# A change to a kernel

A Trainium2 kernel in raw Bass. Each change is traced through the code before it is run; then its result is given, and at the end why.

## The inputs

From the reference program:

~~~python
D_MODEL = 1024
BATCH = 1
SEQ = 256
DEPTH = 1
CTX_LEN = 256
GRID_W = 64
N_HEADS = 8
HEAD_DIM = 64
D_ATTN = N_HEADS * 2 * HEAD_DIM
D_HYENA = D_MODEL
SHORT_CONV = 3
FILTER_EMB = 33
FILTER_ORDER = 64
DECAY_TARGET = 1e-2
FAST_DECAY_PCT = 0.3
SLOW_DECAY_PCT = 1.5
D_FF = 2816
ROPE_THETA = 10000.0
Q_BLOCK = 128
N_MOD = 9
N_PROJ = 3 * D_HYENA + 3 * D_ATTN + 2 * D_MODEL
SPLITS = (3 * D_HYENA, 3 * D_HYENA + D_ATTN, 3 * D_HYENA + 2 * D_ATTN, 3 * D_HYENA + 3 * D_ATTN)
EPS = 1e-6
RWKV_HEAD = 64
RWKV_HEADS = 8
RWKV_DIM = RWKV_HEADS * RWKV_HEAD
W_LORA = 64
A_LORA = 64
G_LORA = 128
DECAY_SCALE = math.exp(-0.5)
LNX_EPS = 64e-5
ATT_HEADS = 8
ATT_KV_HEADS = 2
ATT_HEAD = 64
ATT_DIM = ATT_HEADS * ATT_HEAD
KV_DIM = ATT_KV_HEADS * ATT_HEAD
WINDOW = 128
BLOCK = 128
NEG_INF = -1e30
N_EXPERTS = 16
CAPACITY_FACTOR = 2
EXPERT_FF = 1024
NORM_EPS = 1e-6
RWKV_COLS = 3 * RWKV_DIM + G_LORA + 2 * W_LORA + 2 * A_LORA
_drawn_inputs = setup_inputs
def setup_inputs(seed=0):
    out = dict(first_inputs(seed))
    for name, value in second_inputs(seed + 1).items():
        if name != "x":
            out[name + "_2"] = value
    return out
def setup_inputs(seed=0):
    import zlib
    import numpy as np
    out = dict(_drawn_inputs(seed))
    spreads = {}
    factors = {'norm_g': 3.218,
     'hy_conv_b': 47.46,
     'filt_b1': 5.152,
     'filt_b2': 4.894,
     'filt_b3': 3.166,
     'filt_freq': 8.0,
     'lambda_q1': 5.025,
     'lambda_k1': 7.134,
     'subln_g': 92.349,
     'w_up_f_2': 3.54,
     'w_up_b_2': 3.886,
     'k_k_2': 200.0,
     'ln_x_b_2': 7.825,
     'attn_sink_2': 14.864,
     'a_up_f_2': 2.703,
     'a_up_b_2': 2.935,
     'k_a_2': 3.783,
     'ln_x_w_2': 2.955}
    for name, (base, spread) in spreads.items():
        noise = np.random.default_rng([zlib.crc32(name.encode()), seed]).standard_normal(out[name].shape)
        drawn = base * np.exp(spread * noise) if base else spread * noise
        out[name] = jnp.asarray(drawn.astype(out[name].dtype))
    for name, factor in factors.items():
        out[name] = (out[name] * factor).astype(out[name].dtype)
    return out
~~~

## The kernel

This version passes the check below. Parts that the changes do not touch are left out, as marked.

~~~python
import math
import numpy as np
import concourse.bass as bass
from concourse import mybir
from contextlib import ExitStack
P = 128
D = 1024
T = 256
KD = D // P
D_FF = 2816
FT = D_FF // P
N_MOD = 9
# ... lines 13 to 65 left out
STAGES = [("mlp", {5: 3}), ("lam", {5: 1}), ("ada_head", {7: 2, 6: 2}), ("w4", _rot(8)), ("kdft", _rot(10)),
# ... lines 67 to 105 left out
LONE = 2
# ... lines 107 to 240 left out
def lay_out(inp):
# ... lines 242 to 309 left out
    out = {"ada_head": ada, "ada_rest": ada_rest, "cond_wide": cond_wide, "dense": dense, "experts": experts, "experts_ring": experts_ring, "tokens": tokens, "cond": cond, "cols": cc, "filt": filt,
# ... lines 311 to 313 left out
_ARRAYS = ["ada_head", "ada_rest", "cond_wide", "dense", "experts", "experts_ring", "tokens", "cond", "cols", "filt", "w4", "lora", "router", "zT", "decay", "Fk", "Falt",
           "Fhalf", "rope", "small", "headbc", "masks"]
def build(nc, dram, out_dram):
# ... lines 317 to 320 left out
    mult, add, sub, mx_op, mn_op = ALU.mult, ALU.add, ALU.subtract, ALU.max, ALU.min
    ds = bass.ds
    ctx = ExitStack()
    with ctx:
# ... lines 325 to 331 left out
        def page(at, words, a=None):
            lo = int(at * PAGE)
            v = arena[:, lo:lo + words]
            return v if a is None else v.rearrange("p (n a) -> p n a", a=a)
# ... lines 336 to 351 left out
        sil = sb("sil", [P, 2 * 512])
        sq = sb("sq", [P, 2 * 512])
        ex_late = [[page(5, D), page(5.5, D)], [page(6, D), page(6.5, D)], [page(4.5, D), sil[:, :]],
                   [page(8, D), page(8.5, D)], [page(10.5, D), sq[:, :]], [page(7, D), page(7.5, D)]]
# ... lines 356 to 377 left out
        sil_v = sil[:, :].rearrange("p (s n) -> p s n", n=512)
        sq_v = sq[:, :].rearrange("p (s n) -> p s n", n=512)
# ... lines 380 to 395 left out
        out_s1, out_s2, out_s4 = ([v_.rearrange("p (k n) -> p k n", n=P) for v_ in pair] for pair in (
            (page(19.75, 512), sil[:, 0:512]), (page(13.75, 512), sil[:, 512:1024]), (fh[:, 0:512], fh[:, 512:1024])))
# ... lines 398 to 410 left out
        kv_s1, kv_s2, kv_s4 = ([v_.rearrange("p (k n) -> p k n", n=P) for v_ in pair] for pair in (
            (page(12, 512), sq[:, 0:512]), (page(12.25, 512), sq[:, 512:1024]), (page(12.5, 512), rstd[:, :])))
# ... lines 413 to 513 left out
        qa = sil[:, :].rearrange("p (n a) -> p n a", a=256)
        ka = sq[:, 512:768]
        va = sq[:, 768:1024].rearrange("p (n a) -> p n a", a=128)
# ... lines 517 to 537 left out
        state_v = sq[:, 0:512].rearrange("p (d j n) -> p d j n", d=2, n=64)
        scl = sb("scl", [P, 8])
        raw = sil[:, 0:512]
        rt = sil[:, 512:1024]
# ... lines 542 to 572 left out
        xsum_ready = sem("xsum_ready")
        xsum_used = sem("xsum_used")
        xacc_ready = sem("xacc_ready")
# ... lines 576 to 612 left out
        z_scaled = sem("z_scaled")
        u_ready = sem("u_ready")
        hyena_ready = sem("hyena_ready")
        y_ready = sem("y_ready")
        nm_ready = sem("nm_ready")
        p_ready = sem("p_ready")
        osq_ready = sem("osq_ready")
        hr_ready = sem("hr_ready")
        mix_ready = sem("mix_ready")
        turned = sem("turned")
        gate_done = sem("gate_done")
        ex_half = sem("ex_half")
        us_scaled = sem("us_scaled")
        act_us = sem("act_us")
        kkr_ready = sem("kkr_ready")
        kksq_ready = sem("kksq_ready")
        ss_ready = sem("ss_ready")
        nrm_ready = sem("nrm_ready")
        logs_ready = sem("logs_ready")
        exps_ready = sem("exps_ready")
        kd_scaled = sem("kd_scaled")
        kd_ready = sem("kd_ready")
        keys_ready = sem("keys_ready")
        rk_step = sem("rk_step")
        am_zero = sem("am_zero")
        x_init = sem("x_init")
        x_first = sem("x_first")
        xt_ready = sem("xt_ready")
        nl_ready = sem("nl_ready")
        ad_ready = sem("ad_ready")
        gsq_ready = sem("gsq_ready")
        g_ready = sem("g_ready")
        gates_ready = sem("gates_ready")
        yr_ready = sem("yr_ready")
        aexp = sem("aexp")
        slot_ready = sem("slot_ready")
        oh_ready = sem("oh_ready")
        out_ready = sem("out_ready")
        out_stored = sem("out_stored")
        x_moved = sem("x_moved")
        fin_scaled = sem("fin_scaled")
        fin_diag = sem("fin_diag")
        out_pool = sem("out_pool")
        block = ctx.enter_context(nc.Block())
        assert FILLS["inv0"][4] == 13 + FT // 2 + KD + 5
        def norm_fill(r):
            return r + (FT // 2 if r else 0) + (KD + 5 if r >= 5 else 0) + (2 * (N_LEV - 1) if r >= 13 else 0)
        def sums(r):
            if r in OUT_SUMS:
                return osum_ready, osum_used, OUT_SUMS[r]
# ... lines 663 to 669 stand in the diff
            if n > T:
                return rstd[:, 0:n]
            return (sd if r in OUT_SUMS else rstd)[:, T:T + n]
        RESID = (3, 4, 7, 0)
        def take(pe, stage, b, k):
            v = FILLS[stage][b] + k
            if not (isinstance(v, int) and v == 0):
                pe.wait_ge(evac[b], v)
        def got(eng, stage, b, k):
            eng.wait_ge(full[b], FILLS[stage][b] + k + 1)
        def evacuated(eng, stage, b, k):
            eng.wait_ge(evac[b], FILLS[stage][b] + k + 1)
        class Steps:
            def __init__(self, eng, s):
                self.eng, self.s, self.n = eng, s, 0
            def do(self, ins):
                self.n += 1
                ins.then_inc(self.s, 1)
            def settle(self):
                self.eng.wait_ge(self.s, self.n)
        class Stream:
            def __init__(self, eng, loaded, started, slots, n):
                self.eng, self.loaded, self.started, self.slots, self.n = eng, loaded, started, slots, n
                self.slab, self.at, self.turn = 0, 0, 0
            def block(self):
                first = self.at == 0
                if first:
                    s = self.slab % self.n
                    self.eng.wait_ge(self.loaded[s], 16 * (self.slab // self.n + 1) + self.turn)
                blk_ap = self.slots[self.slab % self.n][:, self.at, :]
                self.at = (self.at + 1) % 16
                if self.at == 0:
                    self.slab += 1
                return blk_ap, first
            def whole(self, slots):
                assert self.at == 0
                s = self.slab % self.n
                self.eng.wait_ge(self.loaded[s], 16 * (self.slab // self.n + 1) + self.turn)
                self.slab += 1
                return slots[s]
            def next_slab(self):
                self.slab += 1
                self.at = 0
            def loop(self, i, per):
                assert self.at == 0 and per % self.n == 0
                self.turn = i * (16 * per // self.n)
            def end_loop(self, per, turns):
                self.turn = 0
                self.slab += per * (turns - 1)
        def kv_blocks(n):
# ... lines 720 to 726 left out
        def _(sp):
# ... lines 728 to 730 left out
            for j in range(KD):
                sp.dma_start(head_flat[j], dram["ada_head"][j]).then_inc(head_in[j], 16)
# ... lines 733 to 776 left out
                    sp.wait_ge(slab_started, m + 2)
                else:
                    got(sp, "wout", 3, 3)
                expert(EX_RING - RING + m % RING)
            expert_late(3)
            sp.wait_ge(full[4], norm_fill(14) + 1)
            expert_late(4)
            sp.wait_ge(x_moved, 2)
            expert_late(5)
            for n in range(2):
                sp.wait_ge(ex_half, 1)
                sp.dma_start(ex_next[n], dram["experts"][EX_RING + EX_LATE + n]).then_inc(ex_next_in[n], 16)
            def step(j, weights, used):
                sp.wait_ge(ex_started, used)
                sp.dma_start(ex_step[j], weights).then_inc(ex_step_in[j], 16)
            for j, used in enumerate((3, 4, 5, 7)):
                step(j, dram["experts_ring"][j], GROUP * used)
            rounds = (EX_STEPS - 1) // 4 - 1
            with sp.Fori(1, 1 + rounds) as i:
                for j in range(4):
                    step(j, dram["experts_ring"][ds(i * 4 + j, 1), :, :].rearrange("s p n -> (s p) n"),
                         i * (4 * GROUP) + GROUP * (4 + j))
            step(0, dram["experts_ring"][EX_STEPS - 2], GROUP * (EX_STEPS + 2))
            sp.wait_ge(ex_started, GROUP * (EX_STEPS + 3))
            for n, (lo, hi) in enumerate(((0, 4), (4, 6), (6, 7), (7, 8))):
                o = slice(lo * D, hi * D)
                sp.dma_start(ex_step[1][:, o], dram["experts_ring"][EX_STEPS - 1][:, o])\
                    .then_inc(ex_last_in[n - 1] if n else ex_step_in[1], 16)
            for n, q_ in enumerate((1, 2, 0, 3)):
                if q_:
                    sp.wait_ge(out_ready, q_)
                else:
                    sp.wait_ge(out_pool, 1)
                sp.dma_start(out_dram[:, 512 * q_:512 * q_ + 512], page(6 + q_ / 4, 512)).then_inc(out_stored, 16)
            sp.wait_ge(out_stored, 64)
        @block.gpsimd
        def _(pool):
            nc.gpsimd.memset(cond_s[:, :], 0.0).then_inc(zeros_set, 1)
            nc.gpsimd.memset(eps[:, 0:1], EPS).then_inc(zeros_set, 1)
            nc.gpsimd.memset(eps[:, 1:2], LNX_EPS).then_inc(zeros_set, 1)
            nc.gpsimd.memset(fh[:, 0:T], 0.0).then_inc(zeros_set, 1)
            def sum_squares(r, n, terms=KD):
                _, _, at = sums(r)
                acc = sum_slot(r, n)
                for j in range(1, terms):
                    pool.wait_ge(xsum_ready, KD * at + j + 1)
                    if j > 1:
                        pool.wait_ge(xsum_used, 7 * at + j)
                    ins = nc.gpsimd.tensor_tensor(acc, square_slot(r, 0, n) if j == 1 else acc, square_slot(r, j, n), add)
                    if j < KD - 1:
# ... lines 827 to 833 stand in the diff
            pool.wait_ge(ws_ready, 1)
            nc.gpsimd.tensor_tensor(in_s2[0], in_s1[0], w[:, 0:4, :], sub).then_inc(ws_ready, 1)
            nc.gpsimd.tensor_tensor(w[:, 8:12, :], w[:, 0:4, :], w[:, 8:12, :], sub).then_inc(ws_ready, 1)
            pool.wait_ge(ws_ready, 2)
            nc.gpsimd.tensor_tensor(in_s4[0], w[:, 4:8, :], in_s2[0], sub).then_inc(ws_ready, 1)
            sum_squares(2, T)
            sum_squares(4, T)
            for k in range(4):
                pool.wait_ge(h_ready, 2 * KD + k + 1)
                ins = nc.gpsimd.tensor_tensor(kv_t1[:, k, :], kv_t3[:, k, :], h1[:, k, 0:T], sub)
            ins.then_inc(ht_ready, 1)
            for k in range(4):
                pool.wait_ge(h_ready, 2 * KD + 4 + k + 1)
                ins = nc.gpsimd.tensor_tensor(kv_t3[:, k, :], h1[:, 4 + k, T:2 * T], kv_t3[:, k, :], sub)
            ins.then_inc(ht_ready, 1)
            pool.wait_ge(ht_ready, 7)
            for k in range(4):
                ins = nc.gpsimd.tensor_tensor(kv_t2[:, k, :], h1[:, 4 + k, T:2 * T], kv_t1[:, k, :], sub)
            ins.then_inc(ht_ready, 1)
            pool.wait_ge(ht_ready, 9)
            for k in range(4):
                ins = nc.gpsimd.tensor_tensor(kv_t4[:, k, :], h1[:, 4 + k, 0:T], kv_t2[:, k, :], sub)
            ins.then_inc(ht_ready, 1)
            for n in range(8):
                slab, s, made = SLAB0["k"] + n, n % 2, 4 * (FT + OUT_SUMMED) + 4 * n
                w0, w1, w2, w3 = kv_blocks(n)
                pool.wait_ge(slab_loaded[slab % RING], 16 * (slab // RING + 1))
                if n > 1:
                    pool.wait_ge(ws_used, FT + OUT_SUMMED + n - 1)
                nc.gpsimd.tensor_tensor(kv_s1[s], w2, w3, add).then_inc(ws_ready, 1)
                pool.wait_ge(ws_ready, made + 1)
                nc.gpsimd.tensor_tensor(kv_s2[s], kv_s1[s], w0, sub).then_inc(ws_ready, 1)
                nc.gpsimd.tensor_tensor(w2, w0, w2, sub).then_inc(ws_ready, 1)
                pool.wait_ge(ws_ready, made + 2)
                nc.gpsimd.tensor_tensor(kv_s4[s], w1, kv_s2[s], sub).then_inc(ws_ready, 1)
            got(pool, "ut", 5, 1)
            got(pool, "ut", 6, 1)
            t1, t2, t3, t4 = (gate_tok[:, 4 * n:4 * n + 4, :] for n in range(4))
            first, second = slice(0, P), slice(P, T)
            nc.gpsimd.tensor_tensor(t1, h1[:, 0:4, second], h1[:, 0:4, first], sub).then_inc(tt_ready, 1)
            nc.gpsimd.tensor_tensor(t3, h1[:, 4:8, second], h1[:, 0:4, second], sub).then_inc(tt_ready, 1)
            pool.wait_ge(tt_ready, 1)
            nc.gpsimd.tensor_tensor(t2, h1[:, 4:8, second], t1, sub).then_inc(tt_ready, 1)
            pool.wait_ge(tt_ready, 3)
            nc.gpsimd.tensor_tensor(t4, h1[:, 4:8, first], t2, sub).then_inc(tt_ready, 1)
            sum_squares(6, P)
            sum_squares(8, P)
            for n in range(END_POOLED):
                (t1, t2, t3, t4), (a1, a2, b1, b2), last = end_tokens(n)
                pool.wait_ge(sv_hid, SEVENS - FT + last + 1)
# ... lines 884 to 889 left out
            sum_squares(10, P)
            sum_squares(12, P, KD - LONE)
# ... lines 892 to 948 left out
            sum_squares(13, P, KD - 1)
            sum_squares(14, P, KD - 1)
# ... lines 951 to 955 left out
        def _(pe):
# ... lines 957 to 977 left out
            def stat_of_sum(r, n):
                pe.wait_ge(oacc_ready if r in OUT_SUMS else xacc_ready, sums(r)[2] + 1)
                if r:
                    pe.wait_ge(evac[4], norm_fill(r))
                mm(ps[4][:, 0:n], lhsT=ones, rhs=sum_slot(r, n), start=True, stop=True).then_inc(full[4], 1)
            def stat_of_sum_and_squares(r, n):
                ready, used, at = sums(r)
                pe.wait_ge(used, 7 * at + KD - LONE)
                pe.wait_ge(evac[4], norm_fill(r))
                mm(ps[4][:, 0:n], lhsT=ones, rhs=sum_slot(r, n), start=True, stop=False)
                for j in range(KD - LONE, KD):
# ... lines 989 to 998 left out
            def ada_sums(stage, k, kp):
                if kp == 0:
                    take(pe, stage, 7, k)
                pe.wait_ge(head_in[4 * k + kp], 16)
                slab = head_flat[4 * k + kp]
                for q_ in range(4):
                    half, par = q_ // 2, q_ % 2
                    ins = mm(ps[7][32 * q_:32 * q_ + 32, :], lhsT=cond_v[:, 2 * kp + par, :],
                             rhs=slab[:, par * D + half * 512:par * D + half * 512 + 512],
                             start=kp == 0, stop=kp == KD // 2 - 1)
                if kp == KD // 2 - 1:
                    ins.then_inc(full[7], 1)
# ... lines 1011 to 1019 left out
                if n == 0:
                    mm(ps[5][0:64, 0:T], lhsT=filt[0:33, 0:64], rhs=zT[0:33, :], start=True, stop=True)\
                        .then_inc(full[5], 1)
                else:
                    pe.wait_ge(sin_ready, n)
                    rows = 64 * n
                    mm(ps[5][0:rows, 0:T], lhsT=filt[:, 64 * n:64 * n + rows], rhs=fh[0:64, 0:T], start=True, stop=True)\
                        .then_inc(full[5], 1)
            def keep_busy(n):
                mm(ps[3][:, 0:n], lhsT=ones, rhs=small[:, 0:n], start=True, stop=True)
            pe.wait_ge(filters_in, 32)
            sine_layer(0)
            pe.wait_ge(consts_in, 16)
            keep_busy(480)
            sine_layer(1)
            keep_busy(480)
            keep_busy(240)
            sine_layer(2)
            pe.wait_ge(cond_ready, 1)
            ada_sums("ada_head", 0, 0)
            pe.wait_ge(consts_in, 16)
            pe.wait_ge(prod_ready, 1)
            take(pe, "lam", 5, 0)
            mm(ps[5][:, 0:2], lhsT=ones[0:64, :], rhs=tiny[0:64, 0:2], start=True, stop=True).then_inc(full[5], 1)
            keep_busy(480)
            pe.wait_ge(w4_ready, 2)
            pe.wait_ge(sin_ready, 3)
            for n in range(8):
                half, tt, part = n // 4, n // 2 % 2, n % 2
                rows = (P, 64)[tt]
                take(pe, "w4", n % 4, half)
                mm(ps[n % 4][:, :], lhsT=fh[0:rows, tt * P:tt * P + P], rhs=w4_parts[part][0:rows, half * 512:half * 512 + 512],
                   start=True, stop=True).then_inc(full[n % 4], 1)
                if n == 3:
                    ada_sums("ada_head", 0, 1)
            for kp in range(2, KD // 2):
                ada_sums("ada_head", 0, kp)
            def filter_spectrum(tiles_):
                for n in tiles_:
                    half, part = n // 5, n % 5
                    for b in range(4):
                        evacuated(pe, "w4", b, half)
                    take(pe, "kdft", n % 4, n // 4)
                    for kt in range(2):
                        lhs = Falt[:, kt, :] if part == 4 else Fk[:, kt, part * P:part * P + P]
                        src = h_dif if part in (2, 3) else h_sum
                        ins = mm(ps[n % 4][:, :], lhsT=lhs, rhs=src[:, kt, half * 512:half * 512 + 512],
                                 start=kt == 0, stop=kt == 1)
                    ins.then_inc(full[n % 4], 1)
            pe.wait_ge(spectra_in, 32)
# ... lines 1070 to 1084 stand in the diff
                    ins = mm(ps[7][:, T + ct:T + ct + 1], lhsT=k_abs[:, ct, :], rhs=ones[:, 0:1], start=True, stop=True)
                ins.then_inc(full[7], 1)
            def part(b, o, lhs, rhs, started=None):
                for k in range(4):
                    ins = mm(ps[b][:, o:o + T], lhsT=lhs(k), rhs=rhs(k), start=k == 0, stop=k == 3)
                    if k == 0 and started is not None:
                        ins.then_inc(started, 1)
                return ins
            def in_plain(at, started=True):
                slot = st.slab % RING
                w, a = ring[slot], SETS[at[1] % 2][0]
                pe.wait_ge(slab_loaded[slot], 16 * (st.slab // RING + 1) + st.turn)
                st.slab += 1
                take(pe, "ffn1_in", a, set_count(at, 1))
                head = at[0] is None and at[1] == 0
                if head:
                    pe.wait_ge(h_ready, 4)
                part(a, 0, lambda k: w[:, k, :], lambda k: h1[:, k, 0:T], slab_started if started else None)
                if head:
                    pe.wait_ge(h_ready, 8)
                part(a, T, lambda k: w[:, 4 + k, :], lambda k: h1[:, 4 + k, 0:T]).then_inc(full[a], 1)
                return w
            def in_summed(at, w, started=False, last=None):
                s, (_, b, c_, d) = at[1] % 2, SETS[at[1] % 2]
                pe.wait_ge(ht_ready, 6)
                pe.wait_ge(ws_ready, pair_count(at, 4, 2))
                take(pe, "ffn1_in", b, set_count(at, 1))
                part(b, 0, lambda k: in_s2[s][:, k, :], lambda k: in_t2[k // 2][:, k % 2, :], slab_started if started else None)
                part(b, T, lambda k: in_s1[s][:, k, :], lambda k: in_t1[:, k, :]).then_inc(full[b], 1)
                pe.wait_ge(ws_ready, pair_count(at, 4, 4))
                take(pe, "ffn1_in", c_, set_count(at, 1))
                part(c_, 0, lambda k: in_s4[s][:, k, :], lambda k: h1[:, 4 + k, T:2 * T])
                part(c_, T, lambda k: w[:, 8 + k, :], lambda k: h1[:, k, T:2 * T]).then_inc(full[c_], 1)
                take(pe, "ffn1_in", d, set_count(at, 1))
                ins = part(d, 0, lambda k: w[:, 12 + k, :], lambda k: in_t4[:, k, :], ws_used)
                if last is None:
                    ins.then_inc(full[d], 1)
                else:
                    last()
            def ffn1_in():
                held = [in_plain((None, q_), q_ == 0) for q_ in range(2)]
                in_summed((None, 0), held[0])
                in_summed((None, 1), held[1], True, kernel_norm)
                with pe.Fori(0, IN_TURNS) as i:
                    st.loop(i, 4)
                    for q_ in range(4):
                        in_summed((i, q_), in_plain((i, q_)))
                st.end_loop(4, IN_TURNS)
            def small_part(b, o, lhs, rhs, started=None):
                for k in range(4):
# ... lines 1135 to 1833 left out
            def stat_column(r):
# ... lines 1835 to 1837 left out
                mm(ps[4][:, 0:1], lhsT=sum_slot(r, P), rhs=ones[:, 0:1], start=True, stop=False)
# ... lines 1839 to 1978 left out
            def group_product(banks, kp, lhs, i, step):
                slab = step_slabs(i, step)
                for par in range(2):
                    for half in range(2):
                        for e in range(GROUP):
                            ins = mm(ps[banks[half]][32 * e:32 * e + 32, :], lhsT=lhs[:, 2 * kp + par, CAP * e:CAP * e + CAP],
                                     rhs=slab[e][par][:, half * 512:half * 512 + 512],
                                     start=kp == 0 and par == 0, stop=kp == KD // 2 - 1 and par == 1)
# ... lines 1987 to 1990 left out
                        if kp == KD // 2 - 1 and par == 1:
                            ins.then_inc(full[banks[half]], 1)
            def group(i, last=False, first=False):
                take(pe, "moe", 5, i * 3)
                take(pe, "moe", 6, i * 3)
                for kp in range(KD // 2):
                    if first and kp == 2:
# ... lines 1998 to 2000 left out
                    if kp > 0:
                        group_product((1, 2), kp, xg, i, 2 * kp)
                    if first and kp == 1:
                        first_gather(0, 4, KD)
                    group_product((5, 6), kp, xg, i, 2 * kp + 1)
# ... lines 2006 to 2021 left out
                if last:
# ... lines 2023 to 2027 left out
                    def column_sums(q_):
                        pe.wait_ge(xsum_ready, KD * len(X_SUMS) + q_ + 1)
                        for dt in (2 * q_, 2 * q_ + 1):
                            for tt in range(2):
                                o = dt % 4 * T + tt * P
                                ins = mm(ps[5 + tt][:, 0:1], lhsT=sq[:, o:o + P], rhs=ones[:, 0:1], start=dt == 0, stop=dt == KD - 1)
                        return ins
                    for q_ in range(3):
                        last_down(q_)
                        if q_ == 2:
                            last_down(3, 0, 4)
                        evacuated(pe, "moe", *last_fill(q_))
                        scatter(q_).then_inc(full[RESID[q_]], 1)
                        if q_ < 2:
                            column_sums(q_).then_inc(xsum_used, 1)
                    last_down(3, 4)
                    column_sums(2)
                    evacuated(pe, "moe", *last_fill(3))
                    scatter(3).then_inc(full[RESID[3]], 1)
                    ins = column_sums(3)
                    ins.then_inc(full[5], 1)
                    take(pe, "moe", 1, 2 * N_GROUPS + 1)
                    take(pe, "moe", 2, 3 * N_GROUPS + 1)
                    pe.wait_ge(fin_diag, 2)
                    for b in (1, 2):
                        mm(ps[b][:, 0:T], lhsT=ones, rhs=rstd_diag.rearrange("p t n -> p (t n)"), start=True, stop=True).then_inc(full[b], 1)
                    return
                evacuated(pe, "moe", 2, i * 3 + 1)
                take(pe, "moe", 1, i * 2 + 1)
                take(pe, "moe", 2, i * 3 + 2)
                for kp in range(KD // 2):
                    if kp % 2 == 0:
                        evacuated(pe, "moe", 5 + kp // 2, i * 3 + 1)
                    group_product((1, 2), kp, hidT, i, 8 + kp)
                gather("moe", i * 3 + 2, i + 1)
                for half in range(2):
                    evacuated(pe, "moe", *((1, i * 2 + 1), (2, i * 3 + 2))[half])
                    scatter(2 * half)
                    scatter(2 * half + 1)
            def gate_start(i):
                take(pe, "moe", 1, i * 2)
                take(pe, "moe", 2, i * 3)
                group_product((1, 2), 0, xg, i, 0)
            evacuated(pe, "gather0", 1, 0)
            gate_start(0)
            group(0, first=True)
            with pe.Fori(1, N_GROUPS - 1) as i:
                evacuated(pe, "moe", 5, i * 3 - 1)
                gate_start(i)
                group(i)
            evacuated(pe, "moe", 5, 3 * N_GROUPS - 4)
            gate_start(N_GROUPS - 1)
            group(N_GROUPS - 1, last=True)
        @block.scalar
        def _(act):
            A = nc.scalar.activation
            act.dma_start(filt, dram["filt"]).then_inc(filters_in, 16)
            act.dma_start(zT, dram["zT"]).then_inc(filters_in, 16)
            act.dma_start(w4, dram["w4"]).then_inc(w4_in, 16)
            act.dma_start(page(13, 2048), dram["decay"]).then_inc(decay_in, 16)
# ... lines 2088 to 2094 stand in the diff
                elif BEFORE[r] in OUT_SUMS:
                    act.wait_ge(oacc_ready, at)
                elif BEFORE[r] is not None:
                    act.wait_ge(full[4], norm_fill(BEFORE[r]) + 1)
                A(square_slot(r, j, n), src, ACT.Square).then_inc(ready, 1)
            def root(r, n):
                act.wait_ge(full[4], norm_fill(r) + 1)
                A(sd[:, 0:n], ps[4][:, 0:n], ACT.Sqrt, bias=eps[:, 0:1], scale=1.0 / D).then_inc(evac[4], 1)
            act.wait_ge(cols_in, 32)
            act.wait_ge(zeros_set, 1)
            A(cond_v[:, :, 0:2], cond[:, :].rearrange("p (k r) -> p k r", r=2), ACT.Silu).then_inc(cond_ready, 1)
            for n in range(3):
                act.wait_ge(arg_ready, n + 1)
                if n == 0:
                    act.wait_ge(zeros_set, 4)
                ins = A(fh[0:64, 0:T], fh[0:64, T:2 * T], ACT.Sin)
                if n == 2:
                    ins = A(fh[64:128, 0:1], fh[64:128, T:T + 1], ACT.Sin, scale=-1.0)
                ins.then_inc(sin_ready, 1)
            act.wait_ge(tokens_in, 16)
            for j in range(KD):
                square(0, j, X[:, j, :], 512)
            def filter_spectrum(tiles_):
                for n in tiles_:
                    half, part = n // 5, n % 5
                    got(act, "kdft", n % 4, n // 4)
                    A(Kspec[:, part, half * 512:half * 512 + 512], ps[n % 4][:, :], ACT.Copy,
                      scale=nobwd0 if part == 2 else 1.0).then_inc(evac[n % 4], 1)
# ... lines 2123 to 2131 stand in the diff
            act.dma_start(router[:, :], dram["router"]).then_inc(router_in, 16)
            def early_gate(q_, b):
                got(act, "ffn2_in", b, 0)
                A(sil_v[:, q_ % 2, 0:T], ps[b][:, 0:T], ACT.Silu).then_inc(evac[b], 1)
            def seven_copy(at):
                s, a = at[1] % 2, TWO_SETS[at[1] % 2][0]
                got(act, "ffn2_seven", a, set_use(at))
                act.wait_ge(sv_base, nth(at, 1, -1))
                A(sv_p1[s][:, 0, :], ps[a][:, 0:P], ACT.Copy).then_inc(sv_copied, 1)
            def seven_gates(at):
                v = sv_sum[at[1] % 2][:, 0, :, :]
                act.wait_ge(sv_third, nth(at, 1, 1))
                A(v, v, ACT.Silu).then_inc(sv_silu, 1)
            def in_copy(at):
                s, a = at[1] % 2, SETS[at[1] % 2][0]
                got(act, "ffn1_in", a, set_count(at, 1))
                if at[0] is not None or at[1] > 1:
                    act.wait_ge(in_hid, pair_count(at, 1, -1))
                A(in_up[s][:, 0, :], ps[a][:, 0:T], ACT.Copy).then_inc(in_copied, 1)
            def in_gates(at):
                s, a = at[1] % 2, SETS[at[1] % 2][0]
                evacuated(act, "ffn1_in", a, set_count(at, 1))
                act.wait_ge(in_third_ready, pair_count(at, 1, 1))
                A(in_gate[s], in_gate[s], ACT.Silu).then_inc(in_silu, 1)
            def ada_load(t, i, turn=0):
                at = i * ADA_TURN + (t + ADA_RING + turn * ADA_TURN)
                act.wait_ge(ada_used, i * (ADA_TURN + 1) + (t + 2 + turn * (ADA_TURN + 1)))
                src = dram["ada_rest"][at] if isinstance(at, int) else dram["ada_rest"][ds(at, 1), :, :].rearrange("s p n -> (s p) n")
                act.dma_start(ada_ring[t], src).then_inc(ada_in[t], 16)
            def leave(stage, r, y, t, at=0, w=T):
                n = t + at // w * KD
                got(act, stage, n % 4, n // 4)
                square(r, t, ps[n % 4][:, 0:w], w)
                A(y[:, t, at:at + w], ps[n % 4][:, 0:w], ACT.Copy).then_inc(evac[n % 4], 1)
            for part in (20, 21):
                A(page(part, 2048), page(part, 2048), ACT.Abs).then_inc(kabs_ready, 1)
            act.wait_ge(cond_wide_in, 16)
            A(cond_wide, cond_wide, ACT.Silu).then_inc(cond_wide_ready, 1)
            in_copy((None, 0))
            in_copy((None, 1))
            in_gates((None, 0))
            act.wait_ge(kn_ready, 1)
            for s in range(ADA_RING):
                act.dma_start(ada_ring[s], dram["ada_rest"][s]).then_inc(ada_in[s], 16)
            with act.Fori(0, IN_TURNS) as i:
                for q_ in range(4):
                    in_copy((i, q_))
                    in_gates((i, q_ - 1))
                    ada_load(q_, i)
# ... lines 2181 to 2542 left out
            for q_ in range(4):
# ... lines 2544 to 2549 left out
                if q_ >= 2:
                    act.wait_ge(xsum_used, 7 * len(X_SUMS) + q_ - 1)
                A(sq[:, q_ % 2 * 512:q_ % 2 * 512 + 512], ps[RESID[q_]][:, :], ACT.Square).then_inc(xsum_ready, 1)
# ... lines 2553 to 2562 left out
        def _(dve):
# ... lines 2564 to 2570 left out
            def add_square(r, j, n):
# ... lines 2572 to 2575 left out
                acc = sum_slot(r, n)
# ... lines 2577 to 2581 left out
            def sum_squares(r, n):
                for j in range(1, KD):
                    add_square(r, j, n)
# ... lines 2585 to 2628 left out
                turn = 0 if at[0] is None else at[0] * 16
                dve.wait_ge(slab_loaded[slot], turn + 16 * (slab // RING + 1))
                if at[0] is not None or at[1] > 1:
                    dve.wait_ge(ws_used, pair_count(at, 1, -1))
                tt_(in_s1[s], w[:, 8:12, :], w[:, 12:16, :], add).then_inc(ws_ready, 1)
                dve.wait_ge(ws_ready, pair_count(at, 4, 1))
                tt_(in_s2[s], in_s1[s], w[:, 0:4, :], sub).then_inc(ws_ready, 1)
                tt_(w[:, 8:12, :], w[:, 0:4, :], w[:, 8:12, :], sub).then_inc(ws_ready, 1)
                dve.wait_ge(ws_ready, pair_count(at, 4, 2))
                tt_(in_s4[s], w[:, 4:8, :], in_s2[s], sub).then_inc(ws_ready, 1)
            TWO_PI_HI, TWO_PI_LO = 6.28125, 2 * math.pi - 6.28125
            ROUND = 1.5 * 2.0 ** 23
            PI = 3.1415925
            dve.wait_ge(cols_in, 32)
            tt_(tiny[0:64, 0:2], c("lam", 0, 2)[0:64], c("lam", 2, 2)[0:64], mult).then_inc(prod_ready, 1)
            for n in range(3):
                if n == 2:
                    dve.wait_ge(w4_in, 16)
                    for m, op in enumerate((add, sub)):
                        tt_(w4_parts[m], w4[:, 0:D], w4[:, D:2 * D], op).then_inc(w4_ready, 1)
                got(dve, "mlp", 5, n)
                rows = P if n == 2 else 64
                a, k1 = fh[0:rows, T:2 * T], fh[0:rows, 2 * T:3 * T]
                ts_(a, ps[5][0:rows, 0:T], c("fb", n)[0:rows], c("ffreq")[0:rows], add, mult).then_inc(evac[5], 1)
                evacuated(dve, "mlp", 5, n)
                do(ts_(k1, a, 1.0 / (2 * math.pi), ROUND, mult, add))
                settle()
                do(ts_(k1, k1, ROUND, None, sub))
                settle()
                do(stt(a, k1, -TWO_PI_HI, a, mult, add))
                settle()
                do(stt(a, k1, -TWO_PI_LO, a, mult, add))
                settle()
                ts_(a, a, PI, -PI, mn_op, mx_op).then_inc(arg_ready, 1)
            got(dve, "lam", 5, 0)
            V.tensor_copy(tiny[:, 2:4], ps[5][:, 0:2]).then_inc(evac[5], 1)
            dve.wait_ge(decay_in, 16)
            for n in range(8):
                half, tt, part = n // 4, n // 2 % 2, n % 2
                o = slice(half * 512, half * 512 + 512)
                got(dve, "w4", n % 4, half)
                tt_((h_sum, h_dif)[part][:, tt, o], ps[n % 4][:, :], decay[:, tt, o], mult).then_inc(evac[n % 4], 1)
            def ada_sums(stage, k):
                got(dve, stage, 7, k)
                V.tensor_copy(ada_rows[k], ps[7][:, :]).then_inc(evac[7], 1)
            def ada_columns(stage, k, m):
                got(dve, stage, 6, k)
                tt_(mods[:, :].rearrange("p (m h j r) -> p m j h r", m=N_MOD, h=2, r=2)[:, m, :, :, :],
                    ps[6][:, 0:16].rearrange("p (m j h r) -> p m j h r", m=1, h=2, r=2),
# ... lines 2678 to 2683 stand in the diff
            do(V.reciprocal(rstd[:, T:2 * T], sd[:, T:2 * T]))
            ada_columns("ada_head", 1, slice(1, 2))
            settle()
            evacuated(dve, "ada_head", 6, 1)
            for r in range(2):
                do(stt(gain_v[:, r, :], mod(1, r), 1.0, g(0), add, mult))
            V.memset(ada_acc[:, :], 0.0).then_inc(ada_used, 1)
            normalise(X, h1, [(0, T, gain_v[:, 0, :], mod(0, 0), 0)])
            for j in range(KD):
                do(stt(h1[:, j, T:2 * T], X[:, j, T:2 * T], gain_v[:, 1, j:j + 1], rstd[:, T:2 * T], mult, mult))
            settle()
            for j in range(KD):
                do(ts_(h1[:, j, T:2 * T], h1[:, j, T:2 * T], mod(0, 1)[:, j:j + 1], None, add))
            settle()
            tt_(in_t1, h1[:, 0:4, T:2 * T], h1[:, 0:4, 0:T], sub).then_inc(ht_ready, 1)
            dve.wait_ge(ht_ready, 1)
            for n in range(2):
                tt_(in_t2[n], h1[:, 4 + 2 * n:6 + 2 * n, T:2 * T], in_t1[:, 2 * n:2 * n + 2, :], sub).then_inc(ht_ready, 1)
            tt_(h1[:, 0:4, T:2 * T], h1[:, 4:8, T:2 * T], h1[:, 0:4, T:2 * T], sub).then_inc(ht_ready, 1)
            dve.wait_ge(ht_ready, 3)
            for n in range(2):
                tt_(in_t4[:, 2 * n:2 * n + 2, :], h1[:, 4 + 2 * n:6 + 2 * n, 0:T], in_t2[n], sub).then_inc(ht_ready, 1)
            dve.wait_ge(kabs_ready, 2)
            do(tt_(h_sum, h_sum, h_dif, mx_op))
            settle()
            tt_(page(21, 1024), h_sum[:, 0, :], h_sum[:, 1, :], add).then_inc(ksum_ready, 1)
            def ada_tile(t, i, turn=0, scratch=sq):
                w = ada_ring[t]
                dve.wait_ge(ada_in[t], i * 16 + 16 * (turn + 1))
                dve.wait_ge(ada_used, i * (ADA_TURN + 1) + (t + 1 + turn * (ADA_TURN + 1)))
                if scratch is sq:
                    stt(scratch[:, :], w, 1.0, cond_wide[:, 0:D], mult, mult, accum_out=ada_acc[:, 2 * t:2 * t + 1])
                else:
                    stt(scratch, w.rearrange("p (k n) -> p k n", n=T), 1.0, cond_wide[:, 0:D].rearrange("p (k n) -> p k n", n=T),
                        mult, mult, accum_out=ada_acc[:, 2 * t:2 * t + 1])
                stt(w, w, 1.0, cond_wide[:, D:2 * D], mult, mult, accum_out=ada_acc[:, 2 * t + 1:2 * t + 2]).then_inc(ada_used, 1)
            def ada_bias(i, turn=0):
                first, n = i * ADA_TURN + (turn * ADA_TURN + N_HEAD_MODS * KD), ADA_TURN
                dve.wait_ge(ada_used, i * (ADA_TURN + 1) + (ADA_TURN + 1) * (turn + 1))
                tt_(mods[:, ds(first * 2, 2 * n)].rearrange("p (j r) -> p j r", r=2),
                    ada_acc[:, 0:2 * n].rearrange("p (j r) -> p j r", r=2),
                    col_sb[:, ds(first + COL0["b_ada"], n)].unsqueeze(2).to_broadcast([P, n, 2]), add).then_inc(ada_used, 1)
            def ada_row(t, turn):
                w = ada_ring[t]
                dve.wait_ge(ada_in[t], 16 * (turn + 1))
                dve.wait_ge(ada_used, t + 1 + turn * (ADA_TURN + 1))
                stt(w, w, 1.0, cond_wide[:, 0:D], mult, mult, accum_out=ada_acc[:, 2 * t:2 * t + 1]).then_inc(ada_used, 1)
            def ada_row_bias(turn):
                first, n = turn * ADA_TURN + N_HEAD_MODS * KD, ADA_TURN
# ... lines 2733 to 3179 left out
            sum_squares(5, P)
# ... lines 3181 to 3623 left out
~~~

## The check

Each version is built for the chip and then run in the instruction-level simulator with its race detector on. The run must end, and the outputs must be finite and agree with the reference within bounds. A version can fail by a data race, a semaphore race, a deadlock, NaN or inf, wrong values, a read of memory that it has not written, or a refusal by the build. The simulator fills memory that was never written with NaN and refuses most reads of bytes that still belong to an earlier tile.

## Change 1, to the kernel above

~~~diff
--- before.py
+++ after.py
@@ -663,7 +663,7 @@
             return xsum_ready, xsum_used, X_SUMS[r]
         def square_slot(r, j, n):
             if n > T:
-                return sq[:, j % 2 * n:j % 2 * n + n]
+                return (sq, sq, sil, page(19, 2 * n))[j // 2][:, j % 2 * n:j % 2 * n + n]
             o = (0 if r in OUT_SUMS else 2 * T) + j % 2 * T + (P if r == 12 and j >= KD - LONE else 0)
             return sq[:, o:o + n]
         def sum_slot(r, n):
@@ -827,7 +827,7 @@
                         ins.then_inc(xsum_used, 2 if j == 1 else 1)
                     else:
                         ins.then_inc(xacc_ready, 1)
-            sum_squares(0, 512)
+            sum_squares(0, 512, KD // 2)
             w = ring[0]
             pool.wait_ge(slab_loaded[0], 16)
             nc.gpsimd.tensor_tensor(in_s1[0], w[:, 8:12, :], w[:, 12:16, :], add).then_inc(ws_ready, 1)
@@ -1070,15 +1070,12 @@
             filter_spectrum(range(1))
             ada_columns("ada_head", 0, 0)
             ada_sums("ada_head", 1, 0)
-            filter_spectrum(range(1, 2))
-            ada_sums("ada_head", 1, 1)
-            filter_spectrum(range(2, 3))
             stat_of_sum(0, 512)
-            ada_sums("ada_head", 1, 2)
-            ada_sums("ada_head", 1, 3)
-            filter_spectrum(range(3, 4))
+            for kp in range(1, KD // 2):
+                ada_sums("ada_head", 1, kp)
+            filter_spectrum(range(1, 3))
             ada_columns("ada_head", 1, 1)
-            filter_spectrum(range(4, 10))
+            filter_spectrum(range(3, 10))
             def kernel_norm():
                 pe.wait_ge(ksum_ready, 1)
                 for ct in range(KD):
@@ -2088,7 +2085,7 @@
             act.dma_start(arena[:, 4 * PAGE:6 * PAGE], dram["tokens"]).then_inc(tokens_in, 16)
             def square(r, j, src, n):
                 ready, used, at = sums(r)
-                if r == 12 and j >= KD - LONE:
+                if r == 12 and j >= KD - LONE or r == 0 and j >= KD // 2:
                     pass
                 elif j >= 2:
                     act.wait_ge(used, 7 * at + j - 1)
@@ -2123,9 +2120,9 @@
             act.wait_ge(consts_in, 16)
             act.wait_ge(zeros_set, 3)
             A(tiny[:, 5:6], eps[:, 0:1], ACT.Sqrt)
-            filter_spectrum(range(3))
+            filter_spectrum(range(1))
             root(0, 512)
-            filter_spectrum(range(3, 10))
+            filter_spectrum(range(1, 10))
             act.dma_start(cond_wide, dram["cond_wide"]).then_inc(cond_wide_in, 16)
             act.dma_start(page(19, 1024), dram["Fhalf"]).then_inc(spectra_in, 16)
             act.dma_start(page(19.5, 512), dram["rope"]).then_inc(spectra_in, 16)
@@ -2678,6 +2675,12 @@
                     c("b_ada", 0, 72).rearrange("p (m h j) -> p m j h", m=N_MOD, h=2)[:, m, :, :].unsqueeze(4)
                     .to_broadcast([P, 1, 4, 2, 2]), add).then_inc(evac[6], 1)
             ada_sums("ada_head", 0)
+            dve.wait_ge(xsum_ready, KD)
+            do(tt_(sil[:, :], sil[:, :], page(19, 1024), add))
+            settle()
+            tt_(sil[:, 0:512], sil[:, 0:512], sil[:, 512:1024], add).then_inc(xsum_used, 3)
+            dve.wait_ge(xsum_used, 7)
+            tt_(sum_slot(0, 512), sum_slot(0, 512), sil[:, 0:512], add).then_inc(xacc_ready, 1)
             ada_columns("ada_head", 0, slice(0, 1))
             inverse_root(0, T)
             ada_sums("ada_head", 1)
~~~

### Trace

1. The diff, hunk by hunk.
 - `square_slot`: for `n > T`, squares 0 to 3 stay in `sq`, squares 4 and 5 go to `sil`, and squares 6 and 7 go to `page(19, 1024)`.
 - Pool: `sum_squares(0, 512, KD // 2)`, so terms 1 to 3 only. This touches `xsum_used` and `xacc_ready`.
 - PE: `stat_of_sum(0, 512)` comes earlier, and the `ada_sums` and `filter_spectrum` calls are regrouped over banks 0 to 3, 4, 6 and 7.
 - ACT `square`: no wait on `used` for r = 0, j >= 4.
 - ACT: `root(0, 512)` comes after one `filter_spectrum` tile instead of three.
 - DVE: three new adds over `sil`, page 19 and `rstd`, a wait on `xsum_ready`, `xsum_used` += 3, a wait for 7, and `xacc_ready` += 1.

2. Slots. `(sq, sq, sil, page(19, 2 * n))[j // 2]` gives j = 0, 1 → `sq` halves 0, 1; j = 2, 3 → `sq` halves 0, 1 again; j = 4, 5 → `sil` halves; j = 6, 7 → page 19 halves. The page view is 1024 words and each slice is 512, so all are in bounds. DVE's first add makes `sil` half 0 = squares 4+6 and half 1 = 5+7. The second add folds the halves, and the third adds the result to `rstd[:, 0:512]`, which holds squares 0 to 3. All eight terms are counted once.

3. Reuse of `sq`. ACT at j = 2 overwrites half 0 after `act.wait_ge(used, 7 * at + j - 1)`. In the old flow the first sum starts its counts at zero, so `at` = 0 and this asks for 1. Pool's j = 1 add reads squares 0 and 1 and increments by 2. ACT's j = 3 asks for 2. Both come after that add, so neither write clobbers an unread square. Squares 4 to 7 have fresh slots and need no such wait.

4. Who else holds `sil` and page 19? No printed line writes `sil` before these squares; its FFN uses come later. The later `act.dma_start(page(19, 1024), dram["Fhalf"])` follows ACT's `root(0, 512)`. That root waits for `full[4]`, which follows `xacc_ready`, which follows DVE's settled read of page 19, so the DMA is ordered. Earlier tenants of page 19 would be in left-out lines, so no finding rests on them.

5. Totals. Pool gives `xsum_used` 2 at j = 1, 1 at j = 2 and 1 at j = 3 (3 < KD - 1), so 4. DVE gives 3, total 7, as the `7 * at` base of later sums needs. `xacc_ready` now comes once, from DVE, since Pool stops short of j = 7. `dve.wait_ge(xsum_used, 7)` needs all four Pool units, so the add into `rstd` comes after Pool's last one. The totals close.

6. Can partial values of `xsum_used` be met the wrong way? Two engines now increment it, so Pool's own waits need a test. Pool executes `if j > 1: pool.wait_ge(xsum_used, 7 * at + j)`: at j = 2 it asks for 2, at j = 3 it asks for 3. The intended 3 is 2 from j = 1 plus 1 from Pool's j = 2. DVE's `.then_inc(xsum_used, 3)` comes after `dve.wait_ge(xsum_ready, KD)`, that is 8 squares by ACT. What do those squares guarantee about Pool? ACT's j = 2 waits for 1, j = 3 for 2, and j = 4 to 7 take `pass`. So 8 squares imply `xsum_used` >= 2 only: Pool's j = 1 is complete, and nothing is known of j = 2 or j = 3.

7. A schedule for it. Pool finishes j = 1 (value 2) and is still in its j = 2 add. ACT writes squares 2 to 7 unhindered, `xsum_ready` reaches 8, and DVE runs its two adds over `sil` and increments by 3: value 5. Pool's j = 3 wait for 3 is then met by DVE while j = 2's increment is missing. That j = 3 add reads `acc` in `rstd`, which j = 2 writes. The Trainium skill says of GpSimd that completion gates only what waits on an instruction's semaphore and does not hold back the next Pool instruction, so queue position does not stand in for that wait.

8. Does anything else on DVE's path order its increment after Pool's j = 3 wait? Before it stand `ada_sums("ada_head", 0)`, which takes `full[7]` from PE, the `xsum_ready` wait, and `settle()` on DVE's own steps. PE's head sums depend on `head_in`, `cond_ready` and earlier filter work, none of them given by Pool's sum. The old code was free of this: only Pool incremented the semaphore in this sum, and DVE had no part. The wait for 7 stands after the increment, so it is too late to order it. The increment of 3 is unordered with Pool's wait for 3, and different increments can meet that wait.

9. PE and ACT reordering. PE issues kdft tile 0, head sum (1, 0), then the statistic. DVE evacuates bank 7 in `ada_sums("ada_head", 0)` before its new adds, so PE's `take` of bank 7 clears. ACT evacuates tile 0 of bank 0, then waits for `full[4]`; PE has no need of tiles 1 and 2 before the statistic. Tile 4 needs bank 0's evacuation, already done, and tile 5 needs bank 1's, which comes after the root. No cycle appears.

10. New operands. All three DVE adds are `[P, 1024]` or `[P, 512]` SBUF operands starting at partition 0, so the quadrant hazard is absent. `do` and `settle` order the first before the second, and the wait for 7 covers both the second add and Pool's final sum.

11. Weighing. Data placement, totals and queue order hold on the printed lines. The fault is the ordering of `xsum_used`: DVE's +3 can satisfy Pool's j = 3 wait ahead of Pool's own j = 2. The ordering gap exists on every schedule, though the bad value arises only on some; a detector that asks for ordered increments should report it in this early phase, ahead of any numerical comparison. A data race on page 19 stays possible only through unseen tenants. The forecast is a semaphore race.

Verdict before the run: it fails with a semaphore race (chance of passing: 17 in 100).

### Result

The version failed with a semaphore race.

~~~text
SemaphoreRace: DVE (I-8960) increments semaphore 174:xsum_used from 4 to 7 and is not ordered after Pool (I-280)'s wait for it >= 3, which can be met by Pool (I-277) (incremented it to 3) and also by this update: on hardware the wait may pass after either.
~~~

## Trying a fix

Steps 6 to 8 found it: I-8960 is the DVE fold whose +3 takes `xsum_used` from 4 to 7, I-277 is Pool's j = 2 add and I-280 the wait for 3. DVE must see Pool's j = 3 count, 4, before its +3.

~~~diff
--- before.py
+++ after.py
@@ -2679,4 +2679,5 @@
             do(tt_(sil[:, :], sil[:, :], page(19, 1024), add))
             settle()
+            dve.wait_ge(xsum_used, 4)
             tt_(sil[:, 0:512], sil[:, 0:512], sil[:, 512:1024], add).then_inc(xsum_used, 3)
             dve.wait_ge(xsum_used, 7)
~~~

Pool's count of 4 comes from its j = 3 add, which follows the wait for 3, so the +3 is now ordered after that wait. The total stays 7. Pool's adds need only squares 0 to 3, and nothing from this DVE code, so no cycle arises. The remaining risk is an unseen tenant of page 19 or `sil`, or a hidden order in the regrouped PE work; neither shows in printed lines. Chance of passing: 84 in 100.

The patched version passed the check.

The run confirms a real cure in the simulator; no chip ran the patched version. "DVE must see Pool's j = 3 count, 4" is too strict: a wait for 3 would also do, since only Pool can reach 3 before DVE's +3. Waiting for 4 gives up the overlap of DVE's fold with Pool's j = 3 add. The change's own parts all stay.

## Why change 1 failed

A wait's count is safe from a further increment that is ordered after the wait, or after the increments that it counted. Before the change Pool alone produced the first sum's counts, in its own order, so both held for Pool's own waits.

On a chip the early pass would let Pool's j = 3 add read `acc` without waiting for j = 2. Each Q7 core takes the same partitions in both adds, and the Trainium skill warns only of reading partitions that a different core wrote, so harm is unclear.

The trace in hindsight. Steps 6 and 8 decided it, and both hold: the eight squares vouch only for Pool's j = 1 add, and the wait for 7 comes too late. Step 7's rise from 2 to 5 is another schedule than the one reported.

The patched version passes with the data placement, totals and PE order unchanged, so in the simulator no earlier tenant of page 19, which the trace had to leave to left-out lines, stood in the way.

To carry over. When another engine is made to increment a semaphore, check, for every wait that does not count the new increment, the first producer's own waits included, that this increment is ordered after the wait or after the increments that the wait counted, not merely that the totals agree.
